# A change to a kernel

A Trainium2 kernel in Tile for eight cores. Each change is traced through the code before it is run; then its result is given, and at the end why.

## The inputs

From the reference program:

~~~python
D_MODEL = 1024
BATCH = 1
SEQ = 256
DEPTH = 1
N_MEM = 256
EPS = 1e-6
NEG = -1e30
ROPE_THETA = 10000.0
MOBA_HEADS = 8
MOBA_HD = 64
MOBA_WIDTH = MOBA_HEADS * MOBA_HD
MOBA_BLOCK = 256
MOBA_TOPK = 3
Q_CHUNK = 128
GMLP_GROUPS = 8
GMLP_GD = 64
GMLP_WIDTH = GMLP_GROUPS * GMLP_GD
GMLP_CHUNK = 128
N_BRANCH = 2
IN_COLS = 3 * MOBA_WIDTH + 2 * GMLP_WIDTH + N_BRANCH * D_MODEL
XA_HEADS = 4
XA_HD = 128
XA_WIDTH = XA_HEADS * XA_HD
PEER_HEADS = 8
PEER_NKEYS = 128
PEER_N = PEER_NKEYS * PEER_NKEYS
PEER_DQ = 256
PEER_TOPK = 16
PEER_TOK_CHUNK = 128
kernel_name = "moba_gmlp_gated_peer_hybrid"
_drawn_inputs = setup_float32
def setup_float32(seed: int = 0) -> dict:
    key = jax.random.key(0)
    ks = jax.random.split(key, 24)
    def nrm(k, shape, scale):
        return jax.random.normal(k, shape, jnp.float32) * scale
    def gain(k, shape):
        return 1.0 + 0.01 * jax.random.normal(k, shape, jnp.float32)
    return {
        "x": nrm(ks[0], (BATCH, SEQ, D_MODEL), 1.0),
        "mem": nrm(ks[1], (BATCH, N_MEM, D_MODEL), 1.0),
        "norm_mix_g": gain(ks[2], (DEPTH, D_MODEL)),
        "w_in": nrm(ks[3], (DEPTH, D_MODEL, IN_COLS), D_MODEL ** -0.5),
        "moba_w_proj": nrm(ks[4], (DEPTH, MOBA_WIDTH, D_MODEL), MOBA_WIDTH ** -0.5),
        "gmlp_norm_g": gain(ks[5], (DEPTH, GMLP_WIDTH)),
        "gmlp_w_s": nrm(ks[6], (DEPTH, GMLP_GROUPS, GMLP_CHUNK, GMLP_CHUNK), GMLP_CHUNK ** -0.5),
        "gmlp_b_s": 1.0 + 0.1 * jax.random.normal(ks[7], (DEPTH, GMLP_GROUPS, GMLP_CHUNK), jnp.float32),
        "gmlp_w_proj": nrm(ks[8], (DEPTH, GMLP_WIDTH, D_MODEL), GMLP_WIDTH ** -0.5),
        "w_out": nrm(ks[9], (DEPTH, D_MODEL, D_MODEL), D_MODEL ** -0.5),
        "norm_xa_g": gain(ks[10], (DEPTH, D_MODEL)),
        "norm_mem_g": gain(ks[11], (DEPTH, D_MODEL)),
        "xa_w_q": nrm(ks[12], (DEPTH, D_MODEL, XA_WIDTH), D_MODEL ** -0.5),
        "xa_w_kv": nrm(ks[13], (DEPTH, D_MODEL, 2 * XA_WIDTH), D_MODEL ** -0.5),
        "xa_w_o": nrm(ks[14], (DEPTH, XA_WIDTH, D_MODEL), XA_WIDTH ** -0.5),
        "norm_ffn_g": gain(ks[15], (DEPTH, D_MODEL)),
        "peer_w_q": nrm(ks[16], (DEPTH, D_MODEL, PEER_HEADS * PEER_DQ), D_MODEL ** -0.5),
        "peer_subkeys": nrm(ks[17], (DEPTH, PEER_HEADS, 2, PEER_NKEYS, PEER_DQ // 2), (PEER_DQ // 2) ** -0.5),
        "peer_w_down": nrm(ks[18], (DEPTH, PEER_N, D_MODEL), D_MODEL ** -0.5),
        "peer_w_up": nrm(ks[19], (DEPTH, PEER_N, D_MODEL), 0.3),
        "final_g": gain(ks[20], (D_MODEL,)),
    }
def setup_float32(seed=0):
    import zlib
    import numpy as np
    out = dict(_drawn_inputs(seed))
    spreads = {}
    factors = {'norm_mix_g': 4.807,
     'gmlp_norm_g': 7.836,
     'norm_xa_g': 8.0,
     'norm_mem_g': 8.0,
     'norm_ffn_g': 32.4,
     'final_g': 34.772}
    for name, (base, spread) in spreads.items():
        noise = np.random.default_rng([zlib.crc32(name.encode()), seed]).standard_normal(out[name].shape)
        drawn = base * np.exp(spread * noise) if base else spread * noise
        out[name] = __import__('jax').numpy.asarray(drawn.astype(out[name].dtype))
    for name, factor in factors.items():
        out[name] = (out[name] * factor).astype(out[name].dtype)
    return out
def setup_inputs():
    return {k: jnp.asarray(v).astype(jnp.bfloat16) for k, v in setup_float32(0).items()}
~~~

## The kernel

This version passes the check below. Parts that the changes do not touch are left out, as marked.

~~~python
import numpy as np
import concourse.bass as bass
from concourse import mybir
BF = mybir.dt.bfloat16
F16 = mybir.dt.float16
F32 = mybir.dt.float32
I32 = mybir.dt.int32
ALU = mybir.AluOpType
ACT = mybir.ActivationFunctionType
AX = mybir.AxisListType
C8 = ("core_a", "core_b", "hbm")
GROUPS = [list(range(8))]
EPS = 1e-6
DEBUG = False
WDB = 4
def input_shard_spec():
    return {
        "gmlp_norm_g": (None, C8),
        "gmlp_w_s": (None, C8, None, None),
        "gmlp_b_s": (None, C8, None),
        "xa_w_kv": (None, None, C8),
        "peer_w_q": (None, None, C8),
        "peer_subkeys": (None, C8, None, None, None),
        "peer_w_down": (None, C8, None),
        "peer_w_up": (None, C8, None),
    }
def kernel(tc, ins, outs):
    nc = tc.nc
    V, S, G, T, Y = nc.vector, nc.scalar, nc.gpsimd, nc.tensor, nc.sync
# ... lines 30 to 38 left out
    def sb(shape, dt, name, tag=None):
        p = late[0] or early
        return p.tile(shape, dt, name=name, tag=tag or name)
    def keep(shape, dt, name):
        return pool.tile(shape, dt, name=name, tag=name)
    def ps(shape, dt, name):
        return psp.tile(shape, dt, name=name, tag="b")
    def after(load, gate):
        tc.add_manual_dep(load.ins, gate.ins.name, mybir.DependencyInfo(
            mybir.DependencyClass.Sync, mybir.DependencyReason.DATA), reason="load order")
    def dump(name, ap, dt):
        if not DEBUG:
            return
        d = nc.dram_tensor("dbg_" + name, list(ap.shape), dt)
        Y.dma_start(out=d[tuple(slice(None) for _ in ap.shape)], in_=ap)
    pid_y = Y.partition_id()
    def const(arr, name):
        return nc.inline_tensor(np.ascontiguousarray(arr), name=name)
# ... lines 57 to 72 left out
    code = np.concatenate([(np.arange(8)[:, None] * 16 + np.arange(8)[None, :]).ravel(),
                           np.arange(8, 16), np.arange(8, 16) * 16])
# ... lines 75 to 87 left out
    queue = []
    def ld(out, in_, depth=3, gate=None):
        i = Y.dma_start(out=out, in_=in_)
        if len(queue) >= depth:
            after(i, queue[-depth])
        if gate is not None:
            after(i, gate)
        queue.append(i)
        return i
# ... lines 97 to 101 left out
    S.dma_start(out=eyeb[:], in_=c_eye[:, :])
    graw0 = sb([8, 128], BF, "graw0")
    S.dma_start(out=graw0[:], in_=ins["norm_mix_g"][0].rearrange("(k p) -> k p", p=128))
    graw = sb([32, 128], BF, "graw")
    wA = sb([128, 8, 320], BF, "wA")
    mem_sb = sb([128, 2, 1024], BF, "mem_sb", tag="x_sb")
    def load_wA(g):
        Y.dma_start(
            out=wA[:, :, 64 * g:64 * g + 64],
            in_=ins["w_in"][0][:, bass.ds(pid_y * 64 + 512 * g, 64)].rearrange("(k p) c -> p k c", p=128),
        )
# ... lines 113 to 116 left out
    for b in range(2):
        ld(wg[:, :, 128 * b:128 * b + 128],
           ins["w_in"][0][:, bass.ds(pid_y * 128 + 2560 + 1024 * b, 128)].rearrange("(k p) c -> p k c", p=128))
    for i, n in enumerate(("norm_xa_g", "norm_mem_g", "norm_ffn_g")):
        Y.dma_start(out=graw[8 * i:8 * i + 8, :], in_=ins[n][0].rearrange("(k p) -> k p", p=128))
    Y.dma_start(out=graw[24:25, :], in_=ins["gmlp_b_s"][0])
    Y.dma_start(out=mem_sb[:], in_=ins["mem"][0].rearrange("(j p) d -> p j d", p=128))
    Y.dma_start(out=cb[:], in_=c_b[:, :])
    ws = sb([128, 128], BF, "ws")
# ... lines 126 to 128 left out
    kvw = sb([128, 8, 128], BF, "kvw")
    ld(kvw[:], ins["xa_w_kv"][0].rearrange("(k p) c -> p k c", p=128))
    xo = sb([32, 1024], BF, "xo")
    wp = sb([128, 8, 1024], BF, "wp")
# ... lines 133 to 138 left out
    for i in range(2):
        for b in range(2):
            for r in range(2):
                o_ = (slice(4 * r, 4 * r + 4), slice(512 * i, 512 * i + 512))
                ld(wp[(slice(64 * b, 64 * b + 64),) + o_], wpv[b][(slice(None),) + o_])
    ld(xo[:], ins["x"][0][bass.ds(pid_y * 32, 32), :])
    wov = ins["w_out"][0].rearrange("(k p) n -> p k n", p=128)
    for i in range(8):
        ld(wo[:, i], wov[:, i])
    xaqv = ins["xa_w_q"][0].rearrange("(k p) n -> p k n", p=128)
    for i in range(4):
        ld(xaq[:, 2 * i:2 * i + 2], xaqv[:, 2 * i:2 * i + 2])
    xaov = ins["xa_w_o"][0].rearrange("(k p) n -> p k n", p=128)
    for i in range(4):
        ld(xao[:, i], xaov[:, i])
    wdT = keep([128, 16, 8, 128], BF, "wdT")
    wup = [keep([128, 8, 1024], BF, "wup0")]
    wuv = ins["peer_w_up"][0].rearrange("(j p) d -> p j d", p=128)
    wd_t = []
    def load_wd(j, **kw):
        t = wdp.tile([128, 1024], BF, name=f"wd{j}", tag="wd")
        ld(t[:], ins["peer_w_down"][0][128 * j:128 * j + 128, :], **kw)
        wd_t.append(t)
    for j in range(WDB):
        load_wd(j)
    ld(sk[:], ins["peer_subkeys"][0, 0].rearrange("a n d -> n a d"))
    ld(pq[:], ins["peer_w_q"][0].rearrange("(k p) n -> p k n", p=128))
    cu = keep([128, 336], I32, "cu")
    ld(cu[:], c_u[:, :])
    for i in range(4):
        ld(wup[0][:, i], wuv[:, i])
    wd_done = [0]
    tps = []
    def fold_T(n):
        for _ in range(n):
            j = wd_done[0]
            if j == 16:
                return
            wd_done[0] = j + 1
            tp = ps([128, 8, 128], BF, f"wdtp{j}")
            for k in range(8):
                T.transpose(tp[:, k, :], wd_t[j][:, 128 * k:128 * k + 128], eyeb[:])
            tps.append((j, tp))
            if j + WDB < 16:
                load_wd(j + WDB)
            if j == 3:
                for i in range(4, 8):
                    ld(wup[0][:, i], wuv[:, i])
    def fold_C(n, copy):
        for _ in range(n):
            if tps:
                j, tp = tps.pop(0)
                copy(wdT[:, j], tp[:])
    V.memset(onesf[:], 1.0)
    V.memset(mhalf[:], -0.5)
    epsc = keep([128, 1], F32, "epsc")
# ... lines 195 to 199 left out
    def warm(n):
        p = ps([128, 512], F32, "warm")
        for _ in range(n):
            T.matmul(p[:], dmy[:, 0:128], dmy[:], start=True, stop=True)
    ms_cm = tc.manual_schedule(engines={mybir.EngineType.PE, mybir.EngineType.Activation, mybir.EngineType.DVE})
    ms_cm.__enter__()
# ... lines 206 to 208 left out
    def gain_cols(raw, n, dst, name):
        p = ps([128, 32], BF, name)
        T.transpose(p[:, 0:n], raw[0:n, :], eyeb[0:n, 0:n])
        V.tensor_copy(dst[:, 0:n], p[:, 0:n])
    gain_cols(graw0, 8, gT0, "gp0")
    def rsqrt_small(ss, n, dim, name, parts=128):
        v = sb([parts, n], F32, name + "_v")
        V.tensor_scalar(v[:], ss, 1.0 / dim, EPS, ALU.mult, ALU.add)
        r = sb([parts, n], F32, name + "_r")
        G.tensor_tensor(r[:], v[:], mhalf[0:parts, 0:n], ALU.pow)
        return r
    def square_rows(src, j, ss, name):
        junk = sb([128, 1024], BF, name + "_junk", tag="junk")
        S.activation(junk[:], src[:, j, :], ACT.Square, accum_out=ss[:, j:j + 1])
    def gained(src, p2, hl, g_of, name):
        pt = ps([128, 2, 256], BF, f"{name}_pt{p2}")
        for i in range(2):
            for j in range(2):
                k = 2 * p2 + i
                T.transpose(pt[:, i, 128 * j:128 * j + 128], src[:, j, 128 * k:128 * k + 128], eyeb[:])
        for i in range(2):
            k = 2 * p2 + i
            S.activation(hl[0][:, k, :], pt[:, i, :], ACT.Copy, scale=g_of(k))
        for i in range(2):
            k = 2 * p2 + i
            V.scalar_tensor_tensor(hl[1][:, k, :], pt[:, i, :], g_of(k), hl[0][:, k, :], ALU.mult, ALU.subtract)
    def bcast_rows(r, name):
        p = ps([128, 256], F32, name + "_p")
        for j in range(2):
            dg = sb([128, 128], F32, f"{name}_d{j}", tag=f"dg{j}")
            V.tensor_scalar(dg[:], eyef[:], r[:, j:j + 1], None, ALU.mult)
            T.matmul(p[:, 128 * j:128 * j + 128], onesf[:], dg[:], start=True, stop=True)
        o = sb([128, 256], F32, name, tag="rows")
        V.tensor_copy(o[:], p[:])
        return o
    xg = [sb([128, 8, 256], BF, "x_h"), sb([128, 8, 256], BF, "x_l")]
    ssx = sb([128, 2], F32, "ssx")
    square_rows(x_sb, 0, ssx, "x")
    for p2 in range(4):
        gained(x_sb, p2, xg, lambda k: gT0[:, k:k + 1], "x")
        if p2 == 1:
            square_rows(x_sb, 1, ssx, "x")
            rx = rsqrt_small(ssx[:], 2, 1024, "x")
    V.tensor_copy(eyeh[:], eyeb[:])
    pg = [ps([128, 128], F32, f"pg{j}") for j in range(2)]
# ... lines 254 to 260 left out
    for j in range(2):
        t = sb([128, 128], F32, f"gug{j}")
        S.activation(t[:], pg[j][:], ACT.Gelu_apprx_tanh, scale=rx[:, j:j + 1])
        gug.append(t)
        jk = sb([128, 64], F32, f"ggj{j}")
        S.activation(jk[:], t[:, 64:128], ACT.Square, accum_out=ssg[:, j:j + 1])
    ssr = sb([128, 8, 2], F32, "ssr")
    with tc.collective(replica_groups=GROUPS, shared_outs=[ssr[:]], sems=1) as cc:
        inc = cc.remote_dma_broadcast_einops(ssr[:], ssg[:], remote_sem=cc.sems[0], repeat="R p f -> S p R f")
        cc.wait_inc(cc.sems[0], inc, acquire=[ssr[:]])
    S.activation(tdm[:], onesf[:, 0:1], ACT.Exp)
    csr = []
    for j in range(2):
        c = sb([128, 2, 32], F32, f"csr{j}")
        V.tensor_scalar(c[:], cst[:, j], rx[:, j:j + 1], None, ALU.mult)
        csr.append(c)
    pa = []
    for j in range(2):
        p = ps([128, 192], F32, f"pa{j}")
        n = 0
        for k in range(8):
            for hl in range(2):
                T.matmul(p[:], xg[hl][:, k, 128 * j:128 * j + 128], wA[:, k, 0:192], start=n == 0, stop=n == 15)
                n += 1
        pa.append(p)
        if j == 0:
            Rx = bcast_rows(rx, "Rx")
    qT = sb([128, 256], BF, "qT")
    kTh = sb([128, 256], BF, "kTh")
    kTl = sb([128, 256], BF, "kTl")
    vh, vl = [], []
    pks = []
    qks = []
    def rope1(j):
        q4 = pa[j][:, 0:128].rearrange("p (q c) -> p q c", c=32)
        ta = sb([128, 4, 32], F32, f"ropa{j}")
        tb = sb([128, 4, 32], F32, f"ropb{j}")
        V.tensor_tensor(ta[:], q4, csr[j][:, 0:1, :].to_broadcast([128, 4, 32]), ALU.mult)
        V.tensor_tensor(tb[:], q4, csr[j][:, 1:2, :].to_broadcast([128, 4, 32]), ALU.mult)
        qk = sb([128, 2, 2, 32], F32, f"qk{j}")
        ta4 = ta[:].rearrange("p (q h) c -> p q h c", h=2)
        tb4 = tb[:].rearrange("p (q h) c -> p q h c", h=2)
        V.tensor_tensor(qk[:, :, 0, :], ta4[:, :, 0, :], tb4[:, :, 1, :], ALU.subtract)
        V.tensor_tensor(qk[:, :, 1, :], ta4[:, :, 1, :], tb4[:, :, 0, :], ALU.add)
        qkf = qk[:].rearrange("p q h c -> p q (h c)")
        pk = sb([128, 3, 2, 64], BF, f"pk{j}")
        kb = qkf[:, 1:2, :].to_broadcast([128, 2, 64])
        S.copy(pk[:, 0, 0, :], qkf[:, 0, :])
        S.copy(pk[:, 1, :, :], kb)
        qks.append((qkf, kb, pk))
        h = sb([128, 64], BF, f"vh{j}")
        S.activation(h[:], pa[j][:, 128:192], ACT.Copy, scale=rx[:, j:j + 1])
        vh.append(h)
        pks.append(pk)
    def rope2(j):
        qkf, kb, pk = qks[j]
        V.tensor_tensor(pk[:, 0, 1, :], qkf[:, 0, :], pk[:, 0, 0, :], ALU.subtract)
        V.tensor_tensor(pk[:, 2, :, :], kb, pk[:, 1, :, :], ALU.subtract)
    def rope3(j):
        l = sb([128, 64], BF, f"vl{j}")
        V.scalar_tensor_tensor(l[:], pa[j][:, 128:192], rx[:, j:j + 1], vh[j][:], ALU.mult, ALU.subtract)
        vl.append(l)
    def flip(j):
        tp = ps([128, 3, 128], BF, f"qktp{j}")
        for i in range(3):
            T.transpose(tp[:, i, :], pks[j][:, i].rearrange("p a c -> p (a c)"), eyeb[:])
        for i, d in enumerate((qT, kTh, kTl)):
            V.tensor_copy(d[:, 128 * j:128 * j + 128], tp[:, i, :])
    def scores(j):
        n = 128 * (j + 1)
        sc = ps([128, 256], F32, f"sc{j}")
        T.matmul(sc[:, :n], eyeb[:], mask[:, j, :n], start=True, stop=False)
        T.matmul(sc[:, :n], qT[:, 128 * j:128 * j + 128], kTh[:, :n], start=False, stop=False)
        T.matmul(sc[:, :n], qT[:, 128 * j:128 * j + 128], kTl[:, :n], start=False, stop=True)
        nm = sb([128, 1], F32, f"nm{j}")
        V.tensor_reduce(nm[:], sc[:, :n], AX.X, ALU.max, negate=True)
        nms = sb([128, 1], F32, f"nms{j}")
        V.tensor_scalar(nms[:], nm[:], 0.125, None, ALU.mult)
        p16 = sb([128, 256], F16, f"p16{j}")
        sm = sb([128, 1], F32, f"sm{j}")
        S.activation(p16[:, :n], sc[:, :n], ACT.Exp, bias=nms[:], scale=0.125, accum_out=sm[:])
        return p16, sm
    ozp = [sb([128, 2, 128], BF, f"ozp{j}") for j in range(2)]
    oz = sb([128, 8, 2, 32], BF, "oz")
    pTs, ops_ = [], []
    def attend_t(j, p16):
        ptp = ps([128, 2, 128], F16, f"ptp{j}")
        for i in range(j + 1):
            T.transpose(ptp[:, i, :], p16[:, 128 * i:128 * i + 128], eyeh[:])
        pT = sb([128, 2, 128], F16, f"pT{j}")
        V.tensor_copy(pT[:, :j + 1], ptp[:, :j + 1])
        pTs.append(pT)
    def attend_a(j):
        pT = pTs[j]
        op = ps([128, 64], F32, f"op{j}")
        for i in range(j + 1):
            T.matmul(op[:], pT[:, i, :], vh[i][:], start=i == 0, stop=False)
            T.matmul(op[:], pT[:, i, :], vl[i][:], start=False, stop=i == j)
        ops_.append(op)
    def ship(j):
        tp = ps([128, 2, 128], BF, f"oztp{j}")
        for h in range(2):
            T.transpose(tp[:, h, :], ozp[j][:, h, :], eyeb[:])
        o_, i_ = oz[:, 4 * j:4 * j + 4].rearrange("p s h t -> p h s t"), tp[:].rearrange("p h (s t) -> p h s t", t=32)
        if j == 0:
            S.copy(o_, i_)
        else:
            V.tensor_copy(o_, i_)
    gp2 = {}
    def gates(b, ks):
        if b not in gp2:
            gp2[b] = ps([128, 256], F32, f"gate{b}")
        for k in ks:
            for hl in range(2):
                T.matmul(gp2[b][:], wg[:, k, 128 * b:128 * b + 128], xg[hl][:, k, :],
                         start=k == 0 and hl == 0, stop=k == 7 and hl == 1)
    mg = [sb([128, 8, 256], BF, "m_h"), sb([128, 8, 256], BF, "m_l")]
    ssm = sb([128, 2], F32, "ssm")
    def mem_pair(p2):
        gained(mem_sb, p2, mg, lambda k: gT[:, 8 + k:9 + k], "m")
    rope1(0)
    rope2(0)
    rope1(1)
    gates(0, range(4))
    flip(0)
    rope2(1)
    gates(0, range(4, 6))
    flip(1)
    gain_cols(graw, 25, gT, "gp")
    for j in range(2):
        square_rows(mem_sb, j, ssm, "m")
    ssum = sb([128, 2], F32, "ssum")
    V.tensor_reduce(ssum[:], ssr[:].rearrange("p r j -> p j r"), AX.X, ALU.add)
    rv = rsqrt_small(ssum[:], 2, 512, "rv")
    s0 = scores(0)
    s1 = scores(1)
    rope3(0)
    rope3(1)
    wtp = ps([128, 128], BF, "wtp")
    T.transpose(wtp[:], ws[:], eyeb[:])
# ... lines 401 to 404 left out
    vns = []
    vnh = [sb([128, 64], BF, f"vnh{j}") for j in range(2)]
    vnl = [sb([128, 64], BF, f"vnl{j}") for j in range(2)]
    for j in range(2):
        vn = sb([128, 64], F32, f"vn{j}")
        V.scalar_tensor_tensor(vn[:], gug[j][:, 64:128], rv[:, j:j + 1], gnb[:], ALU.mult, ALU.mult)
        S.copy(vnh[j][:], vn[:])
        vns.append(vn)
    attend_t(1, s1[0])
    for j in range(2):
        V.tensor_tensor(vnl[j][:], vns[j][:], vnh[j][:], ALU.subtract)
    attend_a(0)
    zps = []
    for j in range(2):
        zp = ps([128, 64], F32, f"zp{j}")
        T.matmul(zp[:], wmT[:], vnh[j][:], start=True, stop=False)
        T.matmul(zp[:], wmT[:], vnl[j][:], start=False, stop=True)
        zps.append(zp)
        if j == 0:
# ... lines 424 to 426 left out
    for j in range(2):
        zu = sb([128, 64], F32, f"zu{j}")
        V.scalar_tensor_tensor(zu[:], zps[j][:], gT[:, 24:25], gug[j][:, 0:64], ALU.add, ALU.mult)
        S.copy(ozp[j][:, 0, 64:128], zu[:])
        zus.append(zu)
    rss = []
# ... lines 433 to 437 left out
    for j in range(2):
        V.tensor_tensor(ozp[j][:, 1, 64:128], zus[j][:], ozp[j][:, 0, 64:128], ALU.subtract)
        V.scalar_tensor_tensor(ozp[j][:, 1, 0:64], ops_[j][:], rss[j][:], ozp[j][:, 0, 0:64], ALU.mult, ALU.subtract)
    for j in range(2):
        ship(j)
    rm = rsqrt_small(ssm[:], 2, 1024, "m")
    ozr = sb([128, 8, 64], BF, "ozr")
    with tc.collective(replica_groups=GROUPS, shared_outs=[ozr[:]], sems=1) as cc:
        inc = cc.remote_dma_broadcast_einops(
            ozr[:], oz[:].rearrange("p s h t -> p s (h t)"), remote_sem=cc.sems[0], rearrange="R p S f -> S p R f")
        cc.wait_inc(cc.sems[0], inc, acquire=[ozr[:]])
    sg = sb([128, 8, 2, 32], F32, "sg")
    def gate_out(b):
        gt = sb([128, 256], F32, f"gt{b}")
        V.tensor_tensor(gt[:], gp2[b][:], Rx[:], ALU.mult)
        S.activation(gt[:], gt[:], ACT.Tanh, scale=0.5)
        G.tensor_scalar(sg[:, :, b, :], gt[:].rearrange("p (s t) -> p s t", t=32), 0.5, 0.5, ALU.mult, ALU.add)
# ... lines 455 to 461 left out
    sgr = sb([128, 8, 64], F32, "sgr")
    with tc.collective(replica_groups=GROUPS, shared_outs=[sgr[:]], sems=1) as cc:
        inc = cc.remote_dma_broadcast_einops(
            sgr[:], sg[:].rearrange("p s b t -> p s (b t)"), remote_sem=cc.sems[0], rearrange="R p S f -> S p R f")
        cc.wait_inc(cc.sems[0], inc, acquire=[sgr[:]])
    kvp = ps([128, 256], F32, "kvp")
    def kv_part(ks):
        for k in ks:
            for hl in range(2):
                T.matmul(kvp[:], kvw[:, k, :], mg[hl][:, k, :], start=k == 0 and hl == 0, stop=k == 7 and hl == 1)
    xop = ps([128, 8, 32], BF, "xop")
    for k in range(8):
# ... lines 474 to 478 left out
    ys2 = []
    for hf in range(2):
        y = [ps([128, 4, 64], F32, f"y{b}{hf}") for b in range(2)]
        for c in range(4 * hf, 4 * hf + 4):
            for r in range(8):
                for b in range(2):
                    lo = 64 * b
                    T.matmul(y[b][:, c - 4 * hf, :], wp[lo:lo + 64, r, 128 * c:128 * c + 128],
                             ozr[lo:lo + 64, r, :], start=r == 0, stop=r == 7)
        ys2.append(y)
    kv_part(range(8))
    Rm = bcast_rows(rm, "Rm")
    kvf = sb([128, 256], F32, "kvf")
    V.tensor_tensor(kvf[:], kvp[:], Rm[:], ALU.mult)
    kvs = sb([128, 2, 256], BF, "kvs")
    S.copy(kvs[:, 0, :], kvf[:])
    V.tensor_tensor(kvs[:, 1, :], kvf[:], kvs[:, 0, :], ALU.subtract)
    kvr = sb([128, 8, 512], BF, "kvr")
    with tc.collective(replica_groups=GROUPS, shared_outs=[kvr[:]], sems=1) as cc:
        inc = cc.remote_dma_broadcast_einops(
            kvr[:], kvs[:].rearrange("p h m -> p (h m)"), remote_sem=cc.sems[0], repeat="R p f -> S p R f")
        cc.wait_inc(cc.sems[0], inc, acquire=[kvr[:]])
    kv4 = kvr[:].rearrange("p r (h m) -> p r h m", h=2)
    x1p = [ps([128, 8, 32], F32, f"x1p{hf}") for hf in range(2)]
    x1t = sb([128, 8, 32], F32, "x1t")
    for hf in range(2):
        mt_ = []
        cs_ = slice(4 * hf, 4 * hf + 4)
        for b in range(2):
            t = sb([128, 4, 2, 32], F32, f"mt{b}{hf}", tag=f"mt{b}")
            V.tensor_tensor(t[:], ys2[hf][b][:].rearrange("p c (h t) -> p c h t", h=2),
                            sg4[:, cs_, b:b + 1, :].to_broadcast([128, 4, 2, 32]), ALU.mult)
            mt_.append(t)
        V.tensor_tensor(mt_[0][:], mt_[0][:], mt_[1][:], ALU.add)
        mf = sb([128, 4, 32], F32, f"mf{hf}", tag="mf")
        V.tensor_tensor(mf[:], mt_[0][:, :, 0, :], mt_[0][:, :, 1, :], ALU.add)
        S.copy(mhl[:, cs_, 0, :], mf[:])
        V.tensor_tensor(mhl[:, cs_, 1, :], mf[:], mhl[:, cs_, 0, :], ALU.subtract)
        for nb in range(8):
            for c in range(4 * hf, 4 * hf + 4):
                for hl in range(2):
                    T.matmul(x1p[hf][:, nb], wo[:, c, 128 * nb:128 * nb + 128], mhl[:, c, hl, :],
                             start=c == 4 * hf and hl == 0, stop=c == 4 * hf + 3 and hl == 1)
    V.tensor_tensor(x1t[:], x1p[0][:], xoT[:], ALU.add)
    v16 = sb([128, 4, 256], F16, "v16")
    vtp = ps([128, 2, 4, 128], F16, "vtp")
    vm = sb([128, 2, 4, 128], F16, "vm")
    V.tensor_tensor(v16[:], kv4[:, 4:8, 0, :], kv4[:, 4:8, 1, :], ALU.add)
    for h in range(4):
        for mt in range(2):
            T.transpose(vtp[:, mt, h, :], v16[:, h, 128 * mt:128 * mt + 128], eyeh[:])
    fold_T(1)
    x1T = keep([128, 8, 32], F32, "x1T")
    xg2 = sb([128, 8, 32], F32, "xg2")
    h2 = sb([128, 8, 2, 32], BF, "h2")
    sq2 = sb([128, 8, 32], F32, "sq2")
    for hf in range(2):
        s_ = slice(4 * hf, 4 * hf + 4)
        V.tensor_tensor(x1T[:, s_], x1p[1][:, s_], x1t[:, s_], ALU.add)
        V.tensor_tensor(xg2[:, s_], x1T[:, s_],
                        gT[:, 4 * hf:4 + 4 * hf].unsqueeze(2).to_broadcast([128, 4, 32]), ALU.mult)
        S.copy(h2[:, s_, 0, :], xg2[:, s_])
        S.activation(sq2[:, s_], x1T[:, s_], ACT.Square)
    for hf in range(2):
        s_ = slice(4 * hf, 4 * hf + 4)
        V.tensor_tensor(h2[:, s_, 1, :], xg2[:, s_], h2[:, s_, 0, :], ALU.subtract)
    S.copy(vm[:], vtp[:])
    fold_C(1, S.copy)
    def rms_cols(sq, name):
        p = ps([32, 1], F32, name + "_p")
        for k in range(8):
            T.matmul(p[:], sq[:, k, :], onesf[:, 0:1], start=k == 0, stop=k == 7)
        return p
    def rsqrt_cols(p, name):
        r = rsqrt_small(p[:], 1, 1024, name, parts=32)
        dg = sb([32, 32], F32, name + "_dg")
        V.tensor_scalar(dg[:], eyef[0:32, 0:32], r[:], None, ALU.mult)
        o = ps([128, 32], F32, name + "_o")
        T.matmul(o[:], onesf[0:32, :], dg[:], start=True, stop=True)
        return o
    st2 = rms_cols(sq2, "st2")
# ... lines 560 to 571 left out
    q2 = sb([128, 2, 4, 32], BF, "q2")
    S.copy(q2[:, 0], q2t[:])
    V.tensor_tensor(q2[:, 1], q2t[:], q2[:, 0], ALU.subtract)
    fold_T(1)
    sc2 = ps([128, 256], F32, "sc2")
    for i, (l, m) in enumerate(((0, 0), (0, 1), (1, 0))):
        for h in range(4):
            T.matmul(sc2[32 * h:32 * h + 32, :], q2[:, l, h, :], kv4[:, h, m, :],
                     start=i == 0, stop=i == 2, tile_position=(0, 32 * h))
    fold_T(2)
    nm2 = sb([128, 1], F32, "nm2")
    V.tensor_reduce(nm2[:], sc2[:], AX.X, ALU.max, negate=True)
    SC2 = 128.0 ** -0.5
    nms2 = sb([128, 1], F32, "nms2")
    V.tensor_scalar(nms2[:], nm2[:], SC2, None, ALU.mult)
    e2 = sb([128, 256], F32, "e2")
    sm2 = sb([128, 1], F32, "sm2")
    S.activation(e2[:], sc2[:], ACT.Exp, bias=nms2[:], scale=SC2, accum_out=sm2[:])
    fold_C(3, S.copy)
    rs2 = sb([128, 1], F32, "rs2")
    V.reciprocal(rs2[:], sm2[:])
    p2 = sb([128, 256], F16, "p2")
    V.tensor_scalar(p2[:], e2[:], rs2[:], None, ALU.mult)
    p2p = ps([128, 2, 128], F16, "p2p")
    for mt in range(2):
        T.transpose(p2p[:, mt, :], p2[:, 128 * mt:128 * mt + 128], eyeh[:])
    fold_T(1)
    p2T = sb([128, 2, 128], F16, "p2T")
    V.tensor_copy(p2T[:], p2p[:])
# ... lines 601 to 605 left out
    V.tensor_copy(o2T[:], o2p[:])
    fold_C(1, S.copy)
    x2T = keep([128, 8, 32], F32, "x2T")
    xg3 = sb([128, 8, 32], F32, "xg3", tag="xg2")
    sq3 = sb([128, 8, 32], F32, "sq3", tag="sq2")
    for hf in range(2):
        s_ = slice(4 * hf, 4 * hf + 4)
        x2p = ps([128, 4, 32], F32, f"x2p{hf}")
        for nb in range(4 * hf, 4 * hf + 4):
            for h in range(4):
                T.matmul(x2p[:, nb - 4 * hf], xao[:, h, 128 * nb:128 * nb + 128], o2T[:, h],
                         start=h == 0, stop=h == 3)
        V.tensor_tensor(x2T[:, s_], x2p[:], x1T[:, s_], ALU.add)
        S.activation(sq3[:, s_], x2T[:, s_], ACT.Square)
        V.tensor_tensor(xg3[:, s_], x2T[:, s_],
                        gT[:, 16 + 4 * hf:20 + 4 * hf].unsqueeze(2).to_broadcast([128, 4, 32]), ALU.mult)
    st3 = rms_cols(sq3, "st3")
    fold_T(1)
    r3 = rsqrt_cols(st3, "st3")
    fold_C(1, S.copy)
    h3 = keep([128, 8, 32], F16, "h3")
    V.tensor_tensor(h3[:], xg3[:], r3[:].unsqueeze(1).to_broadcast([128, 8, 32]), ALU.mult)
    h3r = keep([128, 8, 256], F16, "h3r")
    with tc.collective(replica_groups=GROUPS, shared_outs=[h3r[:]], sems=1) as cc:
        inc = cc.remote_dma_broadcast_einops(
            h3r[:], h3[:].rearrange("p k t -> p (k t)"), remote_sem=cc.sems[0], repeat="R p f -> S p R f")
        cc.wait_inc(cc.sems[0], inc, acquire=[h3r[:]])
        h3_sent = cc.last_trigger
    sel = keep([128, 16], BF, "sel")
    with nc.allow_low_precision("sum of one-hot rows"):
        V.tensor_reduce(sel[:], eyeb[:].rearrange("p (r t) -> p t r", t=16), AX.X, ALU.add)
    skp = ps([128, 2, 128], BF, "skp")
    for a in range(2):
        T.transpose(skp[:, a, :], sk[:, a, :], eyeb[:])
    skT = keep([128, 2, 128], BF, "skT")
    V.tensor_copy(skT[:], skp[:])
    fold_T(4)
    fold_C(1, S.copy)
    fold_C(1, V.tensor_copy)
    fold_C(1, S.copy)
    fold_C(1, V.tensor_copy)
    h3k = h3r[:].rearrange("p r (k t) -> p k r t", t=32)
    pa_cm.__exit__(None, None, None)
    pc_cm = tc.sbuf_pool(name="late", bufs=1, reuse_waits="tile")
    late[0] = pc_cm.__enter__()
    iota = sb([128, 128, 16], BF, "iota")
    ld(iota[:], c_iota[:, :, :])
    wup.append(sb([128, 8, 1024], BF, "wup1"))
    def load_late():
        for i in range(8, 16):
            ld(wup[1][:, i % 8], wuv[:, i], gate=h3_sent)
        ld(gfb[:], ins["final_g"][:].partition_broadcast(16))
    gfb = sb([16, 1024], BF, "gfb")
    sps = []
    for tt in range(2):
        q3T = sb([128, 2, 128], F16, f"q3T{tt}")
        for a in range(2):
            qp = ps([128, 128], F32, f"q3p{tt}{a}")
            for k in range(8):
                T.matmul(qp[:], pq[:, k, 128 * a:128 * a + 128], h3k[:, k, :, 16 * tt:16 * tt + 16],
                         start=k == 0, stop=k == 7)
            (S.copy if tt else V.tensor_copy)(q3T[:, a], qp[:])
        sp = ps([128, 2, 128], F32, f"sp{tt}")
        for a in range(2):
            T.matmul(sp[:, a, :], q3T[:, a, :], skT[:, a, :], start=True, stop=True)
        sps.append(sp)
    act = sb([128, 16, 256], BF, "act")
    aps = {}
    def experts(*js):
        for j in js:
            while wd_done[0] <= j:
                fold_T(1)
                fold_C(1, S.copy)
            if j % 2 == 0:
                aps[j // 2] = ps([128, 2, 256], F32, f"ap{j // 2}")
            for k in range(8):
                T.matmul(aps[j // 2][:, j % 2, :], wdT[:, j, k, :], h3k[:, k], start=k == 0, stop=k == 7)
    def gelu(j2):
        S.activation(act[:, 2 * j2:2 * j2 + 2, :], aps[j2][:], ACT.Gelu_apprx_tanh)
# ... lines 685 to 687 left out
    def route():
# ... lines 689 to 730 left out
        for t in two:
            S.activation(ew[:, t], cv[:, t], ACT.Exp, bias=ncv[:, t:t + 1], accum_out=es[:, t:t + 1])
        ab = sb([128, 2, 2, 16], I32, "ab")
        V.tensor_scalar(ab[:, :, 0, :], cv[:].bitcast(I32), 4, 15, ALU.logical_shift_right, ALU.bitwise_and)
# ... lines 735 to 750 left out
        V.tensor_tensor(pay[:, :, 2], ew[:], rw[:].unsqueeze(2).to_broadcast([128, 2, 16]), ALU.mult)
        with nc.allow_low_precision("one term of each sum is not zero"):
            for t in two:
                V.tensor_reduce(pay[:, t, 0:2], em[:, 2 * t:2 * t + 2], AX.X, ALU.add)
        yield pay
    def post(pay):
        pp = ps([96, 128], BF, "pp")
        T.transpose(pp[:], pay[:].rearrange("p u c k -> p (u c k)"), eyeb[:])
        pT = sb([96, 128], BF, "payT")
        V.tensor_copy(pT[:], pp[:])
        with tc.collective(replica_groups=GROUPS, shared_outs=[rT[:]], sems=1) as cc:
            inc = cc.remote_dma_broadcast_einops(
                rT[:].rearrange("p u c t -> p (u c) t"), pT[:], remote_sem=cc.sems[0],
                rearrange="R (c k) (S t) -> S (R k) c t", sizes=dict(k=16, t=16))
            cc.wait_inc(cc.sems[0], inc, acquire=[rT[:]])
    gr = [sb([128, 8, 256], BF, f"gr{t}") for t in range(2)]
    ohs = {}
    def onehots(tt):
        E1 = sb([128, 128, 16], BF, f"E1{tt}")
        E2 = sb([128, 128, 16], BF, f"E2{tt}")
        V.tensor_tensor(E2[:], iota[:], rT[:, tt, 1:2, :].to_broadcast([128, 128, 16]), ALU.is_equal)
        V.tensor_tensor(E1[:], iota[:], rT[:, tt, 0:1, :].to_broadcast([128, 128, 16]), ALU.is_equal)
        V.tensor_tensor(E1[:], E1[:], rT[:, tt, 2:3, :].to_broadcast([128, 128, 16]), ALU.mult)
        ohs[tt] = (E1, E2)
    def table(tt, copies):
        E1, E2 = ohs[tt]
        gs = sb([128, 8, 16, 16], BF, f"gs{tt}")
        for q in range(4):
            gq = ps([128, 4, 128], F32, f"gq{tt}{q}")
            for i in range(4):
                t = 4 * q + i
                T.matmul(gq[:, i, :], E2[:, :, t], E1[:, :, t], start=True, stop=True)
            copies[q](gs[:, :, :, 4 * q:4 * q + 4].rearrange("p s j t -> p t (s j)"), gq[:])
        with tc.collective(replica_groups=GROUPS, shared_outs=[gr[tt][:]], sems=1) as cc:
            inc = cc.remote_dma_broadcast_einops(
                gr[tt][:], gs[:].rearrange("p s j t -> p s (j t)"), remote_sem=cc.sems[0],
                rearrange="R p S f -> S p R f")
            cc.wait_inc(cc.sems[0], inc, acquire=[gr[tt][:]])
    rt = route()
    next(rt)
    for j in range(5):
        if j < 3:
            fold_T(2)
            fold_C(2, S.copy)
        experts(j)
    load_late()
    post(next(rt))
    onehots(0)
    onehots(1)
    experts(5)
    for j2 in range(3):
        gelu(j2)
    for j2 in range(3, 6):
        experts(2 * j2, 2 * j2 + 1)
        gelu(j2)
    table(0, [S.copy] * 4)
    experts(12, 13)
    gelu(6)
    table(1, [S.copy, V.tensor_copy, S.copy, V.tensor_copy])
    experts(14, 15)
    gelu(7)
    act4 = act[:].rearrange("p j (r t) -> p j r t", t=32)
# ... lines 813 to 815 left out
    for tt in range(2):
# ... lines 817 to 822 left out
    x2hl = sb([32, 2, 1024], BF, "x2hl")
    for dh in range(2):
        p = ps([32, 512], F32, f"x2tm{dh}")
        for d4 in range(4):
            T.transpose(p[:, 128 * d4:128 * d4 + 128], x2T[:, 4 * dh + d4, :], eyef)
        s_ = slice(512 * dh, 512 * dh + 512)
        S.copy(x2hl[:, 0, s_], p[:])
        V.tensor_tensor(x2hl[:, 1, s_], p[:], x2hl[:, 0, s_], ALU.subtract)
    yss = [sb([128, 1024], BF, f"ys{t}") for t in range(2)]
    yrs = [sb([128, 1024], BF, f"yr{t}") for t in range(2)]
    def up(tt, dh):
        yp = ps([128, 512], F32, f"yp{tt}{dh}")
        for j in range(16):
            T.matmul(yp[:], gas[tt][:, j].rearrange("p r t -> p (r t)"),
                     wup[j // 8][:, j % 8, 512 * dh:512 * dh + 512], start=j == 0, stop=j == 15)
        if dh == 0:
            S.copy(yss[tt][:, 0:512], yp[:])
        else:
            V.tensor_copy(yss[tt][:, 512:768], yp[:, 0:256])
            S.copy(yss[tt][:, 768:1024], yp[:, 256:512])
    def swap(tt):
        with tc.collective(replica_groups=GROUPS, shared_outs=[yrs[tt][:]], sems=1) as cc:
            inc = cc.remote_dma_broadcast_einops(
                yrs[tt][:], yss[tt][:], remote_sem=cc.sems[0], rearrange="R (S t) f -> S (R t) f", sizes=dict(t=16))
            cc.wait_inc(cc.sems[0], inc, acquire=[yrs[tt][:]])
    x3s = {}
    def own(tt):
        x3s[tt] = [ps([16, 512], F32, f"x3{tt}{dh}") for dh in range(2)]
        for dh in range(2):
            for i in range(2):
                T.matmul(x3s[tt][dh][:], eyeb[0:32, 16 * tt:16 * tt + 16], x2hl[:, i, 512 * dh:512 * dh + 512],
                         start=i == 0, stop=False)
    def final(tt):
        x3 = x3s[tt]
        ssf = sb([16, 2], F32, f"ssf{tt}")
        fj = sb([16, 512], F32, f"fj{tt}", tag="fj")
        xf = sb([16, 2, 512], F32, f"xf{tt}", tag="xf")
        for dh in range(2):
            T.matmul(x3[dh][:], sel[:], yrs[tt][:, 512 * dh:512 * dh + 512], start=False, stop=True)
        for dh in range(2):
            S.activation(fj[:], x3[dh][:], ACT.Square, accum_out=ssf[:, dh:dh + 1])
        ssf1 = sb([16, 1], F32, f"ssf1{tt}")
        V.tensor_tensor(xf[:, 1], x3[1][:], gfb[:, 512:1024], ALU.mult)
        V.tensor_tensor(ssf1[:], ssf[:, 0:1], ssf[:, 1:2], ALU.add)
        rf = rsqrt_small(ssf1[:], 1, 1024, f"rf{tt}", parts=16)
        V.tensor_tensor(xf[:, 0], x3[0][:], gfb[:, 0:512], ALU.mult)
        of = sb([16, 1024], BF, f"of{tt}")
        V.tensor_scalar(of[:, 0:512], xf[:, 0], rf[:], None, ALU.mult)
        S.activation(of[:, 512:1024], xf[:, 1], ACT.Copy, scale=rf[:])
        with tc.collective(replica_groups=GROUPS, shared_outs=[og[tt][:]], sems=1) as cc:
            inc = cc.remote_dma_broadcast_einops(og[tt][:], of[:], remote_sem=cc.sems[0], repeat="R p f -> S p R f")
            cc.wait_inc(cc.sems[0], inc, acquire=[og[tt][:]])
        Y.dma_start(out=ov[tt], in_=og[tt][:])
    up(0, 0)
    up(0, 1)
    swap(0)
    own(0)
    up(1, 0)
    final(0)
    own(1)
    up(1, 1)
    swap(1)
    final(1)
    ms_cm.__exit__(None, None, None)
    pc_cm.__exit__(None, None, None)
    wd_cm.__exit__(None, None, None)
    ps_cm.__exit__(None, None, None)
    pool_cm.__exit__(None, None, None)
~~~

## The check

Each version is built for the chip and then run in the instruction-level simulator with its race detector on. The run must end, and the outputs must be finite and agree with the reference within bounds. A version can fail by a data race, a semaphore race, a deadlock, NaN or inf, wrong values, a read of memory that it has not written, or a refusal by the build. The simulator fills memory that was never written with NaN and refuses most reads of bytes that still belong to an earlier tile. Tile gives a tile its slot at its first write; tiles of one tag take their slots in the order in which the code first writes them, while other ready work may be reordered; a deadlock over slots is found when the kernel is built. The race detector takes semaphore waits and drains, with what follows from them, as order. Queue order serves between TensorE's matmuls and transposes, except in the row-tile case below; on another engine it does not order a compute instruction's write after an earlier compute instruction's read, whatever the distance. It also counts as data races, when nothing orders them, two engines on one PSUM bank and 32-partition quadrant, reads included; two matmuls from different row tiles of one tiling mode into one bank and quadrant; and two Pool instructions in which different Q7 cores both read or both write the same 16 partitions, the cores being counted from each operand's start partition. A wait on an engine's compute instruction covers its earlier compute instructions. Most reads of SBUF or PSUM bytes last written under another tensor's name are refused, padding included.

## Change 1, to the kernel above

~~~diff
--- before.py
+++ after.py
@@ -165,8 +165,6 @@
     ld(pq[:], ins["peer_w_q"][0].rearrange("(k p) n -> p k n", p=128))
     cu = keep([128, 336], I32, "cu")
     ld(cu[:], c_u[:, :])
-    for i in range(4):
-        ld(wup[0][:, i], wuv[:, i])
     wd_done = [0]
     tps = []
     def fold_T(n):
@@ -182,7 +180,7 @@
             if j + WDB < 16:
                 load_wd(j + WDB)
             if j == 3:
-                for i in range(4, 8):
+                for i in range(8):
                     ld(wup[0][:, i], wuv[:, i])
     def fold_C(n, copy):
         for _ in range(n):
@@ -232,14 +230,14 @@
         for i in range(2):
             k = 2 * p2 + i
             V.scalar_tensor_tensor(hl[1][:, k, :], pt[:, i, :], g_of(k), hl[0][:, k, :], ALU.mult, ALU.subtract)
-    def bcast_rows(r, name):
+    def bcast_rows(r, name, copy=None):
         p = ps([128, 256], F32, name + "_p")
         for j in range(2):
             dg = sb([128, 128], F32, f"{name}_d{j}", tag=f"dg{j}")
             V.tensor_scalar(dg[:], eyef[:], r[:, j:j + 1], None, ALU.mult)
             T.matmul(p[:, 128 * j:128 * j + 128], onesf[:], dg[:], start=True, stop=True)
         o = sb([128, 256], F32, name, tag="rows")
-        V.tensor_copy(o[:], p[:])
+        (copy or V.tensor_copy)(o[:], p[:])
         return o
     xg = [sb([128, 8, 256], BF, "x_h"), sb([128, 8, 256], BF, "x_l")]
     ssx = sb([128, 2], F32, "ssx")
@@ -283,8 +281,6 @@
                 T.matmul(p[:], xg[hl][:, k, 128 * j:128 * j + 128], wA[:, k, 0:192], start=n == 0, stop=n == 15)
                 n += 1
         pa.append(p)
-        if j == 0:
-            Rx = bcast_rows(rx, "Rx")
     qT = sb([128, 256], BF, "qT")
     kTh = sb([128, 256], BF, "kTh")
     kTl = sb([128, 256], BF, "kTl")
@@ -381,14 +377,14 @@
     rope1(0)
     rope2(0)
     rope1(1)
+    Rx = bcast_rows(rx, "Rx", S.copy)
     gates(0, range(4))
     flip(0)
     rope2(1)
     gates(0, range(4, 6))
     flip(1)
     gain_cols(graw, 25, gT, "gp")
-    for j in range(2):
-        square_rows(mem_sb, j, ssm, "m")
+    square_rows(mem_sb, 0, ssm, "m")
     ssum = sb([128, 2], F32, "ssum")
     V.tensor_reduce(ssum[:], ssr[:].rearrange("p r j -> p j r"), AX.X, ALU.add)
     rv = rsqrt_small(ssum[:], 2, 512, "rv")
@@ -411,6 +407,7 @@
         S.copy(vnh[j][:], vn[:])
         vns.append(vn)
     attend_t(1, s1[0])
+    square_rows(mem_sb, 1, ssm, "m")
     for j in range(2):
         V.tensor_tensor(vnl[j][:], vns[j][:], vnh[j][:], ALU.subtract)
     attend_a(0)
@@ -488,17 +485,6 @@
         ys2.append(y)
     kv_part(range(8))
     Rm = bcast_rows(rm, "Rm")
-    kvf = sb([128, 256], F32, "kvf")
-    V.tensor_tensor(kvf[:], kvp[:], Rm[:], ALU.mult)
-    kvs = sb([128, 2, 256], BF, "kvs")
-    S.copy(kvs[:, 0, :], kvf[:])
-    V.tensor_tensor(kvs[:, 1, :], kvf[:], kvs[:, 0, :], ALU.subtract)
-    kvr = sb([128, 8, 512], BF, "kvr")
-    with tc.collective(replica_groups=GROUPS, shared_outs=[kvr[:]], sems=1) as cc:
-        inc = cc.remote_dma_broadcast_einops(
-            kvr[:], kvs[:].rearrange("p h m -> p (h m)"), remote_sem=cc.sems[0], repeat="R p f -> S p R f")
-        cc.wait_inc(cc.sems[0], inc, acquire=[kvr[:]])
-    kv4 = kvr[:].rearrange("p r (h m) -> p r h m", h=2)
     x1p = [ps([128, 8, 32], F32, f"x1p{hf}") for hf in range(2)]
     x1t = sb([128, 8, 32], F32, "x1t")
     for hf in range(2):
@@ -514,6 +500,18 @@
         V.tensor_tensor(mf[:], mt_[0][:, :, 0, :], mt_[0][:, :, 1, :], ALU.add)
         S.copy(mhl[:, cs_, 0, :], mf[:])
         V.tensor_tensor(mhl[:, cs_, 1, :], mf[:], mhl[:, cs_, 0, :], ALU.subtract)
+        if hf == 0:
+            kvf = sb([128, 256], F32, "kvf")
+            V.tensor_tensor(kvf[:], kvp[:], Rm[:], ALU.mult)
+            kvs = sb([128, 2, 256], BF, "kvs")
+            S.copy(kvs[:, 0, :], kvf[:])
+            V.tensor_tensor(kvs[:, 1, :], kvf[:], kvs[:, 0, :], ALU.subtract)
+            kvr = sb([128, 8, 512], BF, "kvr")
+            with tc.collective(replica_groups=GROUPS, shared_outs=[kvr[:]], sems=1) as cc:
+                inc = cc.remote_dma_broadcast_einops(
+                    kvr[:], kvs[:].rearrange("p h m -> p (h m)"), remote_sem=cc.sems[0], repeat="R p f -> S p R f")
+                cc.wait_inc(cc.sems[0], inc, acquire=[kvr[:]])
+            kv4 = kvr[:].rearrange("p r (h m) -> p r h m", h=2)
         for nb in range(8):
             for c in range(4 * hf, 4 * hf + 4):
                 for hl in range(2):
@@ -527,7 +525,6 @@
     for h in range(4):
         for mt in range(2):
             T.transpose(vtp[:, mt, h, :], v16[:, h, 128 * mt:128 * mt + 128], eyeh[:])
-    fold_T(1)
     x1T = keep([128, 8, 32], F32, "x1T")
     xg2 = sb([128, 8, 32], F32, "xg2")
     h2 = sb([128, 8, 2, 32], BF, "h2")
@@ -543,7 +540,6 @@
         s_ = slice(4 * hf, 4 * hf + 4)
         V.tensor_tensor(h2[:, s_, 1, :], xg2[:, s_], h2[:, s_, 0, :], ALU.subtract)
     S.copy(vm[:], vtp[:])
-    fold_C(1, S.copy)
     def rms_cols(sq, name):
         p = ps([32, 1], F32, name + "_p")
         for k in range(8):
@@ -587,7 +583,7 @@
     e2 = sb([128, 256], F32, "e2")
     sm2 = sb([128, 1], F32, "sm2")
     S.activation(e2[:], sc2[:], ACT.Exp, bias=nms2[:], scale=SC2, accum_out=sm2[:])
-    fold_C(3, S.copy)
+    fold_C(2, S.copy)
     rs2 = sb([128, 1], F32, "rs2")
     V.reciprocal(rs2[:], sm2[:])
     p2 = sb([128, 256], F16, "p2")
@@ -653,7 +649,7 @@
     wup.append(sb([128, 8, 1024], BF, "wup1"))
     def load_late():
         for i in range(8, 16):
-            ld(wup[1][:, i % 8], wuv[:, i], gate=h3_sent)
+            ld(wup[1][:, i % 8], wuv[:, i], depth=1 if i == 8 else 3)
         ld(gfb[:], ins["final_g"][:].partition_broadcast(16))
     gfb = sb([16, 1024], BF, "gfb")
     sps = []
@@ -788,13 +784,15 @@
             cc.wait_inc(cc.sems[0], inc, acquire=[gr[tt][:]])
     rt = route()
     next(rt)
-    for j in range(5):
-        if j < 3:
-            fold_T(2)
-            fold_C(2, S.copy)
+    for j in range(2):
+        fold_T(2)
+        fold_C(2, S.copy)
         experts(j)
+    experts(2, 3, 4)
+    post(next(rt))
+    fold_T(2)
+    fold_C(2, S.copy)
     load_late()
-    post(next(rt))
     onehots(0)
     onehots(1)
     experts(5)
@@ -829,22 +827,20 @@
         S.copy(x2hl[:, 0, s_], p[:])
         V.tensor_tensor(x2hl[:, 1, s_], p[:], x2hl[:, 0, s_], ALU.subtract)
     yss = [sb([128, 1024], BF, f"ys{t}") for t in range(2)]
-    yrs = [sb([128, 1024], BF, f"yr{t}") for t in range(2)]
+    yrs = [[sb([128, 512], BF, f"yr{t}{h}") for h in range(2)] for t in range(2)]
     def up(tt, dh):
         yp = ps([128, 512], F32, f"yp{tt}{dh}")
         for j in range(16):
             T.matmul(yp[:], gas[tt][:, j].rearrange("p r t -> p (r t)"),
                      wup[j // 8][:, j % 8, 512 * dh:512 * dh + 512], start=j == 0, stop=j == 15)
-        if dh == 0:
-            S.copy(yss[tt][:, 0:512], yp[:])
-        else:
-            V.tensor_copy(yss[tt][:, 512:768], yp[:, 0:256])
-            S.copy(yss[tt][:, 768:1024], yp[:, 256:512])
-    def swap(tt):
-        with tc.collective(replica_groups=GROUPS, shared_outs=[yrs[tt][:]], sems=1) as cc:
+        (V.tensor_copy if dh else S.copy)(yss[tt][:, 512 * dh:512 * dh + 512], yp[:])
+    def swap(tt, dh):
+        o_ = yrs[tt][dh]
+        with tc.collective(replica_groups=GROUPS, shared_outs=[o_[:]], sems=1) as cc:
             inc = cc.remote_dma_broadcast_einops(
-                yrs[tt][:], yss[tt][:], remote_sem=cc.sems[0], rearrange="R (S t) f -> S (R t) f", sizes=dict(t=16))
-            cc.wait_inc(cc.sems[0], inc, acquire=[yrs[tt][:]])
+                o_[:], yss[tt][:, 512 * dh:512 * dh + 512], remote_sem=cc.sems[0],
+                rearrange="R (S t) f -> S (R t) f", sizes=dict(t=16))
+            cc.wait_inc(cc.sems[0], inc, acquire=[o_[:]])
     x3s = {}
     def own(tt):
         x3s[tt] = [ps([16, 512], F32, f"x3{tt}{dh}") for dh in range(2)]
@@ -852,20 +848,21 @@
             for i in range(2):
                 T.matmul(x3s[tt][dh][:], eyeb[0:32, 16 * tt:16 * tt + 16], x2hl[:, i, 512 * dh:512 * dh + 512],
                          start=i == 0, stop=False)
+    parts = {}
+    def half(tt, dh):
+        if dh == 0:
+            parts[tt] = (sb([16, 2], F32, f"ssf{tt}"), sb([16, 2, 512], F32, f"xf{tt}", tag="xf"))
+        ssf, xf = parts[tt]
+        x3 = x3s[tt][dh]
+        T.matmul(x3[:], sel[:], yrs[tt][dh][:], start=False, stop=True)
+        fj = sb([16, 512], F32, f"fj{tt}{dh}", tag="fj")
+        S.activation(fj[:], x3[:], ACT.Square, accum_out=ssf[:, dh:dh + 1])
+        V.tensor_tensor(xf[:, dh], x3[:], gfb[:, 512 * dh:512 * dh + 512], ALU.mult)
     def final(tt):
-        x3 = x3s[tt]
-        ssf = sb([16, 2], F32, f"ssf{tt}")
-        fj = sb([16, 512], F32, f"fj{tt}", tag="fj")
-        xf = sb([16, 2, 512], F32, f"xf{tt}", tag="xf")
-        for dh in range(2):
-            T.matmul(x3[dh][:], sel[:], yrs[tt][:, 512 * dh:512 * dh + 512], start=False, stop=True)
-        for dh in range(2):
-            S.activation(fj[:], x3[dh][:], ACT.Square, accum_out=ssf[:, dh:dh + 1])
+        ssf, xf = parts[tt]
         ssf1 = sb([16, 1], F32, f"ssf1{tt}")
-        V.tensor_tensor(xf[:, 1], x3[1][:], gfb[:, 512:1024], ALU.mult)
         V.tensor_tensor(ssf1[:], ssf[:, 0:1], ssf[:, 1:2], ALU.add)
         rf = rsqrt_small(ssf1[:], 1, 1024, f"rf{tt}", parts=16)
-        V.tensor_tensor(xf[:, 0], x3[0][:], gfb[:, 0:512], ALU.mult)
         of = sb([16, 1024], BF, f"of{tt}")
         V.tensor_scalar(of[:, 0:512], xf[:, 0], rf[:], None, ALU.mult)
         S.activation(of[:, 512:1024], xf[:, 1], ACT.Copy, scale=rf[:])
@@ -874,14 +871,20 @@
             cc.wait_inc(cc.sems[0], inc, acquire=[og[tt][:]])
         Y.dma_start(out=ov[tt], in_=og[tt][:])
     up(0, 0)
+    swap(0, 0)
     up(0, 1)
-    swap(0)
+    swap(0, 1)
     own(0)
     up(1, 0)
+    swap(1, 0)
+    half(0, 0)
+    half(0, 1)
     final(0)
     own(1)
     up(1, 1)
-    swap(1)
+    swap(1, 1)
+    half(1, 0)
+    half(1, 1)
     final(1)
     ms_cm.__exit__(None, None, None)
     pc_cm.__exit__(None, None, None)
~~~

### Trace

1. The hunks, in the diff's order.
- Loads of `wup[0][:, 0:4]` move from before the folds into the `j == 3` branch, which now loads eight slices.
- `bcast_rows` gains a `copy` argument. `Rx` moves after `rope1(1)` and is copied by ACT (tags `dg0`, `dg1`, `rows`).
- `square_rows(mem_sb, 1, ...)` moves after `attend_t(1, ...)`.
- The `kvf`/`kvs`/`kvr` block and its collective move into `if hf == 0` of the x1 loop.
- One `fold_T(1)` and one `fold_C(1, S.copy)` go, and `fold_C(3)` becomes `fold_C(2)` (tag `wd`, PSUM tag `b`, `wdT`).
- `load_late` loses the gate on `h3_sent`, and its first load has depth 1.
- The expert loop runs for two trips, then `experts(2, 3, 4)`, `post`, a fold pair, `load_late`.
- `yrs` becomes four `[128, 512]` tiles, `swap` takes a half, and `half` is split from `final`.

2. wup0. Does any matmul read slices 0 to 3 before their load is issued? The branch runs when the fourth fold is written, at `fold_T(1)` after the `p2p` transposes. The readers are in `up`, far below, and wait for the DMA through the tile's dependencies. Every slice 0 to 7 is written by `for i in range(8)`.

3. Rx. `rx` is made during the `gained` loop, and `gate_out` is the first reader of `Rx`. The move stays between them. The new copy is ACT reading fp32 PSUM and writing fp32 SBUF, which the Trainium skill's PSUM page allows. The matmuls write `p` before it, and Tile orders PE against ACT on that bank. Nothing else uses tag `rows` until `Rm`.

4. ssm. Column 1 is now written later, yet `rm = rsqrt_small(ssm[:], ...)` is after the ship loop and follows both writes. The `junk` output has one tag and one engine in order, with Tile adding waits between its tiles.

5. kv block. `kvp` and `Rm` are made before the x1 loop. `kv4` is bound in trip 0 and first used after the loop, at `v16`. Can the longer life of `kvp` close a slot cycle? Printed first writes run xop, y00, y10, y01, y11, kvp, Rm_p, x1p0: eight tiles in all. `kvf` is written on DVE before x1p0 is needed by it, so its read of `kvp` does not wait for x1p0. `kvs` gets row 0 from ACT and row 1 from DVE before the broadcast. This move closes.

6. Fold counts in the passing version. `fold_T`: 1, 1, 2, 1, 1, 4 gives 10, and three trips of 2 give 16. `fold_C`: 1, 3, 1, 1, then four single calls, gives 10, and 6 more gives 16. The two are equal before the expert of each of these trips, at 12, 14 and 16, so every `wdT[:, j]` is filled before its expert. Here the guard `while wd_done[0] <= j` is never true.

7. Fold counts after the change. At `fold_C(2, S.copy)` after `e2`, `fold_T` has run 1 + 2 = 3 times, so blocks 0, 1, 2 are in `tps`. Two are popped and block 2 stays. Then T 4, C 3; T 5, C 4; `fold_T(4)` gives T 9 and four copies give C 8. The remainder in `tps` is one entry at each pause.

8. Does the expert loop catch up? Trip 0: T 11, C 10. `experts(0)` reads `wdT[:, 0]`, copied. Trip 1: T 13, C 12. `experts(2, 3, 4)` reads blocks 2 to 4, copied. After `post`: T 15, C 14. Copied blocks are 0 to 13, and `tps` holds block 14. Blocks 5 to 13 are read by experts 5 to 13, all copied.

9. `experts(14, 15)`. For j = 14, `while wd_done[0] <= j` compares 15 <= 14, which is false, so no fold and no copy is written. The next line allocates `aps[7]`, and then `T.matmul(aps[j // 2][:, j % 2, :], wdT[:, j, k, :], ...)` reads `wdT[:, 14]`. Its only writer, `copy(wdT[:, j], tp[:])` with j = 14, has not been traced.

10. For j = 15: 15 <= 15 holds. `fold_T(1)` transposes block 15 and appends it. `fold_C(1, S.copy)` pops the oldest entry, which is block 14, so ACT writes `wdT[:, 14]` after the eight matmuls that wanted it. The matmuls then read `wdT[:, 15]`. Block 15 stays in `tps` and no later printed line pops it.

11. Could a left-out line even the counts? Lines 560 to 571 and 601 to 605, parts of `route`, and a few others are left out. A hidden `fold_C` before the `e2` point can pop only what a hidden `fold_T` has appended, so the remainder there would persist. A later surplus pop would do nothing in the passing code, because `if tps:` would be false. Such a line cannot be excluded, but the printed counts balance exactly at 16 and 16 without one.

12. Does Tile repair the order? Its dependencies follow the traced accesses. The read of block 14 precedes the write in PE and ACT program order, so that write only waits for the read. `wdT` comes from `keep` under its own tag, and nothing else writes those bytes under this name. The read is therefore of bytes without a writer on every schedule.

13. Does an extra held bank deadlock first? After tp8 come q3p00, q3p01, sp0, q3p10, q3p11, sp1, tp9, tp10. If tp10 needs tp8's slot, it waits for the ACT copy of tp8, whose source transposes are already before it on PE. That copy waits on nothing from tp10, so no cycle appears.

14. Late loads. `load_late` is called after `gfb` is bound. With depth 1 the first load waits on `queue[-1]`, an already issued load, so no wait points forward. Losing the gate changes timing, while the slices are read in `up` after tile waits.

15. Tail. `yrs[tt][dh]` has shape `[128, 512]`, matching the source slice and the matmul operand. `half` fills `ssf[:, dh]` and `xf[:, dh]` for both dh before `final` reads them. `xf` of tt = 1 is first written after `final(0)` in DVE and ACT order, and Tile adds the slot wait. `own` opens each x3 bank with `start=i == 0` before `half` closes it. Nothing breaks here.

16. Weighing. The moved loads, the kv block and the split tail close. The fold imbalance is certain on the printed lines: experts 14 and 15 read `wdT` blocks that were never written. The forecast is a failure by a read of unwritten memory, at the `wdT[:, 14]` matmuls.

Verdict before the run: it reads memory that it has not written, or goes out of bounds (chance of passing: 6 in 100).

### Result

The version read memory that it had not written, or went out of bounds.

~~~text
concourse.bass_interp.WorkerFailure: Worker process crashed during simulation: 1 (exit code 1), 2 (exit code 1), 3 (exit code 1), 4 (exit code 1), 5 (exit code 1), 6 (exit code 1), 7 (exit code 1), 8 (exit code 1)
Worker 1 raised RuntimeError: Attempt to read data for sbuf tensor wdT_178 (id: 28) accessed memory that's uninitialized
(The other workers' errors are in this exception's `raised`, and on stderr.)
~~~

## Trying a fix

Steps 9 and 10 found it: `wdT_178` is the tile whose block 14 `experts(14, 15)` reads uncopied, and workers 1 to 8 trace alike. `fold_C(2, S.copy)` set it off, leaving one of three folds pending; popping all three there mends block 15 too.

~~~diff
--- before.py
+++ after.py
@@ -584,5 +584,5 @@
     sm2 = sb([128, 1], F32, "sm2")
     S.activation(e2[:], sc2[:], ACT.Exp, bias=nms2[:], scale=SC2, accum_out=sm2[:])
-    fold_C(2, S.copy)
+    fold_C(3, S.copy)
     rs2 = sb([128, 1], F32, "rs2")
     V.reciprocal(rs2[:], sm2[:])
~~~

Both counts now run 3, 4, 5, 9, 11, 13, 15, so block 14 is copied before its expert, and the guard at j = 15 folds and copies block 15 before its matmuls. No tile is added, and `wdtp2` frees its bank earlier. The remaining risk is a fault hidden behind the first, most likely in the split swaps or the late loads, whose waits seem complete on the printed lines. Chance of passing: 85 in 100.

The patched version passed the check.

The run confirms that `fold_C(3, S.copy)` cures the fault: each block now has its copy written before its expert. The patched version was not run on a chip. The patch takes back one line of the change, the deferral of block 2's copy past the `fold_C` after `e2`, and keeps the rest. A third copy in the fold pair after `post`, or a guard that also tests pending copies, are other places to mend.

## Why change 1 failed

The deciding rule comes from the code and the message: for most reads, these matmuls' among them, a write of the same tile's bytes must come before the first read in program order. Before the change each printed pause ended with nothing pending in `tps`, so a guard that counts transposes also vouched for the copies. A chip would be harmed too: by the code, experts 14 and 15 would use whatever those bytes held (not run).

The trace in hindsight. The cause was reached. Steps 7 to 10 decided it, and they hold.

Step 16 is false in "`wdT` blocks that were never written", and step 12 in "bytes without a writer": block 14 does get its copy, after its matmuls, as step 10 says. Only block 15 has none.

Step 11 rested on left-out lines. The result shows that no hidden copy made up the shortfall. A hidden extra transpose would not cure the fault, since 14 copies would still leave blocks 14 and 15 unwritten at their reads. The failing version was built and reached the simulator, so the build found no deadlock over slots, as steps 5 and 13 say. The patched version no longer holds the extra bank of step 13, but it keeps the tail, and its pass supports step 15 in the simulator.

To carry over. When a change drops or moves calls that fill and drain a queue of pending tiles, total the fills and the drains separately up to each consumer, and check which of the two a catch-up guard really tests.
